# A change to a kernel

A Trainium2 kernel in Tile. Each change is traced through the code before it is run; then its result is given, and at the end why.

## The inputs

From the reference program:

~~~python
D_MODEL = 1024
BATCH = 1
SEQ = 256
DEPTH = 2
GRID_W = 64
CTX_LEN = 256
EPS = 1e-6
CONV_DIM = 512
CONV_K = 31
MLSTM_HEADS = 4
MLSTM_DIM = 1024
MLSTM_HEAD_DIM = MLSTM_DIM // MLSTM_HEADS
MLSTM_CHUNK = 64
M_INIT = -1e30
ATTN_HEADS = 8
ATTN_KV_HEADS = 2
ATTN_GROUP = ATTN_HEADS // ATTN_KV_HEADS
ATTN_HEAD_DIM = 64
ATTN_DIM = ATTN_HEADS * ATTN_HEAD_DIM
KV_DIM = ATTN_KV_HEADS * ATTN_HEAD_DIM
Q_BLOCK = 128
ROPE_THETA = 10000.0
D_FF = 2816
FFN_CONV_K = 3
N_BRANCH = 3
IN_SIZES = (2 * CONV_DIM, 3 * MLSTM_DIM, MLSTM_DIM, 4 * MLSTM_HEADS, ATTN_DIM, KV_DIM, KV_DIM, N_BRANCH * D_MODEL)
N_IN = sum(IN_SIZES)
HEAD_DIM = 64
ROT_DIM = HEAD_DIM // 4
ROPE_THETA_2 = 500000.0
DIFF_HEADS = 4
DIFF_VDIM = 2 * HEAD_DIM
SB_HEADS = 8
MOBA_HEADS = 8
MOBA_BLOCK = 256
MOBA_TOPK = 3
MOBA_Q_CHUNK = 64
FFN_DIM = 2816
NORM_EPS = 1e-6
DIFF_QK_W = DIFF_HEADS * 2 * HEAD_DIM
DIFF_W = DIFF_HEADS * DIFF_VDIM
SB_W = SB_HEADS * HEAD_DIM
MOBA_W = MOBA_HEADS * HEAD_DIM
def setup_inputs(seed=0):
    out = dict(first_inputs(seed))
    for name, value in second_inputs(seed + 1).items():
        if name != "x":
            out[name + "_2"] = value
    return out
def setup_inputs(seed=0):
    import zlib
    import numpy as np
    out = dict(_drawn_inputs(seed))
    spreads = {}
    factors = {'norm1_w': 4.37,
     'norm2_w': 4.007,
     'branch_gate_b': 8.0,
     'conv_dw_b': 3.169,
     'conv_ln_w': 6.954,
     'conv_ln_b': 5.573,
     'mlstm_norm_w': 8.0,
     'q_norm_w': 8.0,
     'k_norm_w': 8.0,
     'ffn_conv_b': 3.202,
     'diff_norm_g_2': 16.924,
     'g_ffn1_pre_2': 11.202,
     'g_ffn1_post_2': 22.498,
     'g_mix_post_2': 12.475,
     'g_ffn2_pre_2': 15.287,
     'g_ffn2_post_2': 30.911,
     'lam_q1_2': 2.833,
     'g_mix_pre_2': 3.004}
    for name, (base, spread) in spreads.items():
        noise = np.random.default_rng([zlib.crc32(name.encode()), seed]).standard_normal(out[name].shape)
        drawn = base * np.exp(spread * noise) if base else spread * noise
        out[name] = jnp.asarray(drawn.astype(out[name].dtype))
    for name, factor in factors.items():
        out[name] = (out[name] * factor).astype(out[name].dtype)
    return out
~~~

## The kernel

This version passes the check below. Parts that the changes do not touch are left out, as marked.

~~~python
import math
from contextlib import ExitStack, nullcontext
import numpy as np
import concourse.bass as bass
import concourse.tile as tile
from concourse import mybir
from concourse._compat import with_exitstack
import concourse._compat as _compat
def _warn_once_fixed(msg, *args, **kwargs):
    kwargs.pop("level", None)
    pass
_compat.warn_once_per_call_stack = _warn_once_fixed
_compat.log.warn_once_per_call_stack = _warn_once_fixed
try:
    import concourse.bass as _b
    _b.log.warn_once_per_call_stack = _warn_once_fixed
except Exception:
    pass
F32 = mybir.dt.float32
F32R = mybir.dt.float32r
AF = mybir.ActivationFunctionType
OP = mybir.AluOpType
AX = mybir.AxisListType
PSUM = bass.MemoryType.PSUM
P = 128
D = 1024
KD = D // P
DEPTH = 2
CTX = 256
SEQ = 256
TOK = CTX + SEQ
MH = 4
DFF = 2816
NF = DFF // P
EPS = 1e-6
WI_ORDER = 39
CH = 8
SP = 8
HALVES = np.arange(64).reshape(2, 32).T.reshape(-1)
FRONT = np.concatenate([np.arange(16).reshape(2, 8), np.arange(16, 64).reshape(8, 6).T]).T.reshape(-1)
def _chunks(n, size=CH):
    return [min(size, n - i) for i in range(0, n, size)]
ORDER = [(kind, h) for h in range(MH) for kind in "mc"]
# ... lines 44 to 65 left out
def _offsets(table, spec):
    o = 0
    for name, n in spec:
        table[name] = (o, n)
        o += n
    return o
# ... lines 72 to 77 left out
CST = {}
NCST = _offsets(CST, [
# ... lines 80 to 82 left out
def _blocks(w):
    k, n = w.shape[0] // P, w.shape[1] // P
    return w.reshape(k, P, n, P).transpose(2, 0, 1, 3)
def _fan(b, n):
    return np.concatenate([np.swapaxes(b[:n], 0, 1).reshape(-1, P, P), b[n:].reshape(-1, P, P)])
def _branch(wo, wg, group):
    both = [b.reshape(KD // group, -1, P, P) for b in (_blocks(wo), _blocks(wg))]
    return np.concatenate(both, axis=1)
def _pack(blocks, sizes):
    flat = blocks.reshape(-1, P, P)
    parts, i = [], 0
    for s in sizes:
        parts.append(flat[i:i + s].transpose(1, 0, 2).reshape(-1))
        i += s
    return np.concatenate(parts)
def _cols(v):
    return v.reshape(-1, P).transpose(1, 0)
# ... lines 100 to 102 left out
    def put(name, v):
        o, n = CST[name]
        c[:, o:o + n] = v
# ... lines 106 to 129 left out
def _layout(inp):
# ... lines 131 to 141 left out
    for l in range(DEPTH):
# ... lines 143 to 149 left out
        parts = [gates, ak[:, rows[:P]], av, aq[:, rows][:, head]]
# ... lines 151 to 174 left out
        p1.append(np.concatenate([
# ... lines 176 to 178 left out
            np.tile(a["q_norm_w"][l][HALVES], 2)[:, None], np.tile(a["k_norm_w"][l][HALVES], 2)[:, None],
# ... lines 180 to 193 left out
        parts = []
# ... lines 195 to 216 left out
class _Stream:
    def __init__(self, kb, ap, layer, sizes):
        self.kb = kb
        base = layer * sum(sizes) * P * P
        self.loads = []
        for s in sizes:
            self.loads.append((s, bass.AP(tensor=ap.tensor, offset=ap.offset + base, ap=[[s * P, P], [1, s * P]])))
            base += s * P * P
        self.raw, self.nraw, self.h, self.nh = None, 0, None, 0
    def take(self, width=1):
        if self.h is None or self.hp >= self.nh:
            if self.raw is None or self.rp >= self.nraw:
                self.nraw, src = self.loads.pop(0)
                self.raw, self.rp = self.kb.load(src, self.nraw * P), 0
            self.nh = min(SP, self.nraw - self.rp)
            self.h, self.l = self.kb.wsplit(self.raw[:, self.rp * P:(self.rp + self.nh) * P], self.nh * P)
            self.rp += self.nh
            self.hp = 0
        o = self.hp * P
        self.hp += width
        return self.h[:, o:o + width * P], self.l[:, o:o + width * P]
class _K:
    def __init__(self, ctx, tc, a):
        self.ctx, self.tc, self.nc, self.a = ctx, tc, tc.nc, a
        self.queues = {}
        self.extra, self.wturn = None, [0, 0]
        self.last_load = None
        self.nsplit, self.held = 0, None
        self.last_mm = None
        self.ada1 = False
    def act(self, out, in_, func, **kw):
        return self.nc.scalar.activation(out, in_, func, **kw)
    def stt(self, out, in0, s, in1, op0, op1):
        self.nc.vector.scalar_tensor_tensor(out, in0, s, in1, op0=op0, op1=op1)
    def tt(self, out, in0, in1, op):
        self.nc.vector.tensor_tensor(out, in0, in1, op=op)
    def ptt(self, out, in0, in1, op):
        self.nc.gpsimd.tensor_tensor(out, in0, in1, op=op)
    def ts(self, out, in0, s0, s1, op0, op1=None):
        if op1 is None:
            self.nc.vector.tensor_scalar(out, in0, s0, None, op0=op0)
        else:
            self.nc.vector.tensor_scalar(out, in0, s0, s1, op0=op0, op1=op1)
    def table(self, func):
        self.act(self.small(1), self.zeroc, func)
    def split(self, h, l, src):
        self.nc.scalar.copy(h, src)
        self.tt(l, src, h.bitcast(F32), OP.subtract)
    def more_weights(self, stack, name, raw, parts):
        self.extra = (stack.enter_context(self.tc.tile_pool(name=name, bufs=1)), raw, parts)
        stack.callback(setattr, self, "extra", None)
    def wslot(self, kind):
        both = [(self.wpool, 2 if kind else 3)]
        if self.extra:
            both.append((self.extra[0], self.extra[1 + kind]))
        i = self.wturn[kind] % sum(n for _, n in both)
        self.wturn[kind] += 1
        return both[0] if i < both[0][1] else both[1]
    def load(self, src, n):
        pool, bufs = self.wslot(0)
        raw = pool.tile([P, CH * P], F32, name="raw", bufs=bufs)
        self.last_load = self.nc.sync.dma_start(raw[:, :n], src).ins
        return raw
    def wsplit(self, raw, n):
        pool, bufs = self.wslot(1)
        h = pool.tile([P, SP * P], F32R, name="wh", bufs=bufs)
        l = pool.tile([P, SP * P], F32R, name="wl", bufs=bufs)
        self.nsplit += 1
        held = self.held and self.nsplit >= self.held[0]
        with self.tc.issue_after(self.held[1]) if held else nullcontext():
            self.split(h[:, :n], l[:, :n], raw)
        if held and self.nsplit > self.held[0] + 1:
            self.held = None
        return h, l
    def hold_splits(self, ins):
        self.held = self.nsplit + 2 + (self.extra[2] if self.extra else 0) - 0, ins.ins
    def warm(self, n):
        ps = self.aux(256)
        x = self.idle
        with self.tc.issue_after(self.last_mm) if self.last_mm else nullcontext():
            for _ in range(int(n)):
                self.last_mm = self.nc.tensor.matmul(ps[0:32], x, x[:, 0:1].to_broadcast([P, 256]), start=True, stop=True).ins
    def queue(self, name, interval, depth, *gens, early=True):
        q = self.queues.setdefault(name, {"credit": 0.0, "wait": [], "live": []})
        q["interval"], q["depth"] = interval, depth
        q["wait"] += [(g, early) for g in gens]
    def step(self, q):
        for item in list(q["live"]):
            if not self.run(item):
                q["live"].remove(item)
        if len(q["live"]) < q["depth"] and q["wait"]:
            item = q["wait"].pop(0)
            if self.run(item):
                q["live"].append(item)
    def run(self, item):
        gen, early = item
        with self.soon() if early else nullcontext():
            return next(gen, self) is not self
    def tick(self, us):
        for q in self.queues.values():
            if not q["wait"] and not q["live"]:
                q["credit"] = 0.0
                continue
            q["credit"] += us
            while q["credit"] >= q["interval"]:
                q["credit"] -= q["interval"]
                self.step(q)
    def flush(self, name):
        q = self.queues.get(name)
        while q and (q["wait"] or q["live"]):
            self.step(q)
    def lin(self, ps, st, xs, kt, cols=slice(None)):
        mm = self.nc.tensor.matmul
        xh, xl = xs
        for k in range(kt):
            h, l = st.take()
            mm(ps, h, xh[:, k, cols], start=k == 0, stop=False)
            mm(ps, h, xl[:, k, cols], start=False, stop=False)
            self.last_mm = mm(ps, l, xh[:, k, cols], start=False, stop=k == kt - 1).ins
        self.tick(kt * 3 * ps.shape[-1] / 2400.0)
    def lins(self, banks, st, xs, cols=slice(None)):
        mm = self.nc.tensor.matmul
        xh, xl = xs
        for k in range(KD):
            for bank in banks:
                for ps in bank:
                    h, l = st.take()
                    mm(ps, h, xh[:, k, cols], start=k == 0 and ps is bank[0], stop=False)
                    mm(ps, h, xl[:, k, cols], start=False, stop=False)
                    self.last_mm = mm(ps, l, xh[:, k, cols], start=False, stop=k == KD - 1 and ps is bank[-1]).ins
        self.tick(KD * 3 * sum(ps.shape[-1] for bank in banks for ps in bank) / 2400.0)
    def vmm(self, ps, xs, k, t0, w, start, stop):
        mm = self.nc.tensor.matmul
        xh, xl = xs[0][:, k, t0:t0 + P], xs[1][:, k, t0:t0 + P]
        mm(ps, xh, w[0], start=start, stop=False)
        mm(ps, xl, w[0], start=False, stop=False)
        mm(ps, xh, w[1], start=False, stop=stop)
    def mm3(self, o, w, x, start, stop):
        mm = self.nc.tensor.matmul
        mm(o, w[0], x[0], start=start, stop=False)
        mm(o, w[0], x[1], start=False, stop=False)
        mm(o, w[1], x[0], start=False, stop=stop)
    def banks(self, mm, aux):
        self.nmm, self.naux = mm, aux
        return self.tc.tile_pool(name="psum", bufs=1, space=PSUM)
    def mmt(self, n=512):
        t = self.psum.tile([P, 512], F32, name="mm", bufs=self.nmm)
        return t[:, :n]
    def tiles(self, n):
        t = self.mmt()
        return [t[:, i:i + n] for i in range(0, 512, n)]
    def aux(self, n=512):
        t = self.psum.tile([P, 512], F32, name="aux", bufs=self.naux)
        return t[:, :n]
    def tmp(self, n=512, name="t512", bufs=6):
        if name == "t512" and self.spare is not None:
            self.turn = (self.turn + 1) % (bufs + 1)
            if self.turn == 0:
                return self.spare.tile([P, 512], F32, name="spare", bufs=1)[:, :n]
        return self.tmpp.tile([P, 512], F32, name=name, bufs=bufs)[:, :n]
    def small(self, n, name="small"):
        t = self.smallp.tile([P, 16], F32, name=name, bufs=20)
        return t[:, :n]
    def pow_half(self, m):
        r = self.small(m.shape[-1])
        self.ptt(r, m, self.mhalf[:, :m.shape[-1]], OP.pow)
        return r
    def soon(self):
        return self.tc.high_priority(400)
    def token_sums(self, parts):
        nb = parts[0].shape[-1] // P
        pc = self.aux(nb)
        for i, ss in enumerate(parts):
            for b in range(nb):
                self.last_mm = self.nc.tensor.matmul(pc[:, b:b + 1], ss[:, b * P:(b + 1) * P], self.onec,
                                      start=i == 0 and b == 0, stop=i == len(parts) - 1 and b == nb - 1).ins
        return pc
    def spread(self, r):
        nb = r.shape[-1]
        pb = self.aux(nb * P)
        for b in range(nb):
            self.last_mm = self.nc.tensor.transpose(pb[:, b * P:(b + 1) * P], r[:, b:b + 1].to_broadcast([P, P]), self.ident).ins
        return pb
    def rstd(self, parts, inv, add=EPS):
        pc = self.token_sums(parts)
        m = self.small(pc.shape[-1])
        if isinstance(add, float):
            self.ts(m, pc, inv, add, OP.mult, OP.add)
        else:
            self.stt(m, pc, inv, add, OP.mult, OP.add)
        return self.pow_half(m), m
    def sumsq(self, tiles):
        n = tiles[0].shape[-1]
        ss = self.tmp(n, "ss", 2)
        for i, t in enumerate(tiles):
            if i == 0:
                self.act(ss, t, AF.Square)
            else:
                sq = self.tmp(n)
                self.act(sq, t, AF.Square)
                self.tt(ss, ss, sq, OP.add)
        return ss
    def setup(self):
        nc, tc, ctx, a = self.nc, self.tc, self.ctx, self.a
        c = self.cpool = ctx.enter_context(tc.tile_pool(name="cst", bufs=1))
        self.tmpp = ctx.enter_context(tc.tile_pool(name="tmp", bufs=2))
        self.spare = None
        self.smallp = ctx.enter_context(tc.tile_pool(name="small", bufs=2))
        self.wpool = ctx.enter_context(tc.tile_pool(name="w", bufs=1))
        cc = c.tile([P, 16], F32, name="cc")
        nc.scalar.dma_start(cc, a["cc"])
        self.cst1 = c.tile([P, NCST1], F32, name="cst1")
        self.consts(self.cst1, 0)
        self.p1 = c.tile([P, DEPTH * NPAR1], F32, name="p1")
        self.p2 = c.tile([P, DEPTH * NPAR2], F32, name="p2")
        self.mhalf = c.tile([P, 8], F32, name="mhalf")
        nc.gpsimd.memset(self.mhalf, -0.5)
        self.onec = self.ones[:, 0:1]
        self.selr = c.tile([P, 36], F32R, name="selr")
        self.idle = c.tile([P, 32], F32R, name="idle")
        self.zeroc = c.tile([P, 1], F32, name="zeroc")
        nc.gpsimd.memset(self.zeroc, 0.0)
        self.cpad = c.tile([P, KD, 32], F32, name="cpad")
        nc.gpsimd.memset(self.cpad, 0.0)
        for w in range(2):
            self.act(self.cpad[:, :, w], cc[:, w * 8:(w + 1) * 8], AF.Silu)
        self.mod = [c.tile([P, 48, 2], F32, name=f"mod{l}") for l in range(DEPTH)]
    def consts(self, tile_, first):
        n = tile_.shape[-1]
        for name, (o, w) in CST.items():
            if first <= o < first + n:
                setattr(self, name, tile_[:, o - first:o - first + w])
    def load_x(self):
        self.xx, xc = self.x_tiles(F32)
        self.x = (xc, self.xx)
        self.nc.sync.dma_start(self.xx, self.a["xT"][1])
        self.nc.sync.dma_start(xc, self.a["xT"][0])
    def x_tiles(self, ty):
        return self.cpool.tile([P, KD, SEQ], ty, name="xx"), self.xp.tile([P, KD, CTX], ty, name="xc")
    def load_consts(self):
        nc = self.nc
        nc.scalar.dma_start(self.cst1, self.a["cst"][:, :NCST1])
        nc.scalar.copy(self.selr, self.sel)
        nc.scalar.copy(self.idle, self.ident[:, 0:32])
        nc.scalar.dma_start(self.p1, self.a["par1"])
        nc.scalar.dma_start(self.p2, self.a["par2"])
    def par(self, l, name):
        o, n = PAR1[name]
        return self.p1[:, l * NPAR1 + o:l * NPAR1 + o + n]
    def par2(self, l, name):
        o, n = PAR2[name]
        return self.p2[:, l * NPAR2 + o:l * NPAR2 + o + n]
    def half_params(self):
        self.bgh, self.cwh, self.lnwh, self.lnbh, self.mnwh = [], [], [], [], []
        for l in range(DEPTH):
            for lst, name in ((self.bgh, "bgb"), (self.cwh, "cw"), (self.lnwh, "lnw"), (self.lnbh, "lnb"),
                              (self.mnwh, "mnw")):
                t = self.par(l, name)
                self.ts(t, t, 0.5, None, OP.mult)
                lst.append(t)
    def ada_group(self, l, g, pool, bufs=1):
        nc = self.nc
        ps = self.aux()
        for k, c in [(k, c) for k in range(KD) for c in range(2)]:
            src = self.a["ada"][l, k * P:(k + 1) * P, g * 2048:(g + 1) * 2048].rearrange("p (j c n) -> p j c n", j=4, c=2)
            raw = pool.tile([P, 4, 256], F32, name="araw", bufs=bufs)
            with self.tc.issue_after(self.last_load) if bufs == 1 else nullcontext():
                nc.sync.dma_start(raw, src[:, :, c, :])
            for j in range(4):
                nc.tensor.matmul(ps[32 * j:32 * j + 32, c * 256:(c + 1) * 256], self.cpad[:, k, :], raw[:, j, :],
                                 start=k + c == 0, stop=k + c == KD)
            if k < KD - 1 or c == 0:
                yield
        s = self.tmp()
        nc.scalar.copy(s, ps)
        yield
        pt = self.aux()
        for i in range(4):
            nc.tensor.transpose(pt[:, i * P:(i + 1) * P], s[:, i * P:(i + 1) * P], self.ident)
        ptv = pt.rearrange("p (i j r) -> p i j r", i=4, j=4)
        for j in range(4):
            o = 16 * g + 4 * j
            b = self.par(l, "adab")[:, o:o + 4]
            self.tt(self.mod[l][:, o:o + 4, :], ptv[:, :, j, 0:2], b[:, :, None].to_broadcast([P, 4, 2]), OP.add)
    def mod_scale(self, l, part, wname, name):
        s = self.cpool.tile([P, KD, 2], F32, name=name)
        m = self.mod[l][:, part * 8:(part + 1) * 8, :]
        w = self.par(l, wname)
        self.stt(s, m, 1.0, w[:, :, None].to_broadcast([P, KD, 2]), OP.add, OP.mult)
        return s
    def token_scale(self, parts, warm=True):
        if warm:
            self.warm(5)
        with self.soon():
            r, _ = self.rstd(parts, 1.0 / D)
        if warm:
            self.warm(9)
        with self.soon():
            rb = self.spread(r)
        if warm:
            self.warm(18)
        return rb
    def modnorm(self, l, scale, part_shift, segs, xs, rb):
        shift = self.mod[l][:, part_shift * 8:(part_shift + 1) * 8, :]
        with self.soon():
            for k in range(KD):
                nq = 256 * len(segs)
                v, w = self.tmp(nq), self.tmp(nq)
                for i, s in enumerate(segs):
                    c = slice(i * 256, (i + 1) * 256)
                    sc, sh = scale[:, k, 1 - s:2 - s], shift[:, k, 1 - s:2 - s]
                    self.tt(v[:, c], self.x[s][:, k, :], rb[:, c], OP.mult)
                    j = self.act(xs[0][:, k, c], v[:, c], AF.Identity, scale=sc, bias=sh)
                    if k == 6:
                        self.hold_splits(j)
                    self.nc.gpsimd.tensor_scalar(w[:, c], v[:, c], sc, sh, op0=OP.mult, op1=OP.add)
                self.tt(xs[1][:, k, :nq], w, xs[0][:, k, :nq].bitcast(F32), OP.subtract)
    def square(self, n, segs, parts):
        nq = 256 * len(segs)
        sq = self.tmp(nq, "ss", 2) if n in (0, KD - 1) else self.tmp(nq)
        for i, s in enumerate(segs):
            self.act(sq[:, i * 256:(i + 1) * 256], self.x[s][:, n, :], AF.Square)
        if n == 0 or n == KD - 1:
            parts.append(sq)
        else:
            self.ptt(parts[0], parts[0], sq, OP.add)
    def block1(self, l, parts):
        tc = self.tc
        segs = [0, 1] if l == 0 else [1]
        nq = 256 * len(segs)
        st = {k: _Stream(self, self.a["a_" + k], l, STREAMS1[k]) for k in STREAMS1}
        with ExitStack() as lay:
            if l == 0:
                ada = lay.enter_context(tc.tile_pool(name="ada", bufs=1))
            else:
                self.spare, self.turn = lay.enter_context(tc.tile_pool(name="spare", bufs=1)), 0
                lay.callback(setattr, self, "spare", None)
            xp = lay.enter_context(tc.tile_pool(name=f"xn{l}", bufs=1))
            xs = (xp.tile([P, KD, TOK], F32R, name="xh"), xp.tile([P, KD, TOK], F32R, name="xl"))
            with ExitStack() as ph:
                if l == 0:
                    rb = self.token_scale(parts, False)
                    with tc.tile_pool(name="ada0", bufs=1) as ap:
                        for _ in self.ada_group(0, 0, ap, 16):
                            pass
                else:
                    self.more_weights(ph, f"wm{l}", 0, 1)
                    rb = self.token_scale(parts)
                    if not self.ada1:
                        with tc.tile_pool(name="ada1", bufs=1) as ap:
                            for g in range(3):
                                for _ in self.ada_group(1, g, ap, 16):
                                    pass
                self.modnorm(l, self.mod_scale(l, 1, "n1", f"sc1_{l}"), 0, [0, 1], xs, rb)
                if l == 0 or not self.ada1:
                    self.half_params()
                    self.setup2()
                if l == 0:
                    self.queue("ada", 5.4, 1, self.ada_group(0, 1, ada), self.ada_group(0, 2, ada))
                parts = self.mixers(l, st, xs, segs, nq)
                self.flush("ada")
            with ExitStack() as ph:
                self.more_weights(ph, f"wf{l}", 2, 2)
                if l == 0:
                    self.ada1 = True
                    self.queue("ada", 7.0, 1, *[self.ada_group(1, g, ada) for g in range(3)])
                self.table(AF.Silu)
                self.modnorm(l, self.mod_scale(l, 4, "n2", f"sc2_{l}"), 3, segs, xs, self.token_scale(parts))
                parts = self.conv_ffn(l, st, xs, segs, nq)
                self.flush("ada")
                return parts
    def residual(self, ps, n, gate, l, segs, parts=None):
        g = self.mod[l][:, gate * 8:(gate + 1) * 8, :]
        for i, s in enumerate(segs):
            x = self.x[s][:, n, :]
            self.stt(x, ps[:, i * 256:(i + 1) * 256], g[:, n, 1 - s:2 - s], x, OP.mult, OP.add)
        if parts is not None:
            self.square(n, segs, parts)
    def out(self, st, as_, kt, gate, l, segs, last=True):
        nq = 256 * len(segs)
        parts = [] if last else None
        tiles = [(n,) for n in range(KD)] if nq == 512 else [(0, 1), (2, 3), (4, 5), (6,), (7,)]
        for ns in tiles:
            bank = self.mmt(len(ns) * nq)
            for i, n in enumerate(ns):
                self.lin(bank[:, i * nq:(i + 1) * nq], st, as_, kt)
            with self.soon():
                for i, n in enumerate(ns):
                    self.residual(bank[:, i * nq:(i + 1) * nq], n, gate, l, segs, parts)
        return parts
    def conv_ffn(self, l, st, xs, segs, nq):
        tc = self.tc
        ns = len(segs)
        fw = self.par(l, "fw").rearrange("p (j t) -> p j t", t=3)
        fb = self.par(l, "fb")
        halves = 2 if l == 0 else 1
        nh = NF // halves
        G = 512 // nq
        cols = slice(0, nq)
        with tc.tile_pool(name=f"ffn{l}", bufs=1) as fp:
            for hf in range(halves):
                a_ = (fp.tile([P, nh, nq], F32R, name="ah"), fp.tile([P, nh, nq], F32R, name="al"))
                ready = []
                for jj in range(nh):
                    j = hf * nh + jj
                    if not ready:
                        banks = [self.tiles(nq) for _ in range(2 if hf + jj == 0 else G % 2 + 1)]
                        if hf + jj == 0:
                            self.lins(banks, st["wup"], xs, cols)
                        ready = [ps for bank in banks for ps in bank]
                        if hf + jj:
                            for ps in ready:
                                self.lin(ps, st["wup"], xs, KD, cols)
                    us, ready = ready[:2], ready[2:]
                    with self.soon():
                        for part in range(2):
                            ps, c = us[part], part * NF + j
                            u = self.tmp(nq)
                            self.act(u, ps, AF.Identity, scale=fw[:, c, 1:2], bias=fb[:, c:c + 1])
                            pv = ps.rearrange("p (s n) -> p s n", s=ns)
                            uv = u.rearrange("p (s n) -> p s n", s=ns)
                            self.stt(uv[:, :, 1:], pv[:, :, :255], fw[:, c, 0:1], uv[:, :, 1:], OP.mult, OP.add)
                            self.stt(uv[:, :, :255], pv[:, :, 1:], fw[:, c, 2:3], uv[:, :, :255], OP.mult, OP.add)
                            us[part] = u
                        s = self.tmp(nq)
                        self.act(s, us[1], AF.Silu)
                        v = self.tmp(nq)
                        self.tt(v, us[0], s, OP.mult)
                        self.split(a_[0][:, jj, :], a_[1][:, jj, :], v)
                parts = self.out(st["wdn"], a_, nh, 5, l, segs, hf == halves - 1)
        return parts
    def mixers(self, l, st, xs, segs, nq):
        tc = self.tc
        G = 512 // nq
# ... lines 651 to 653 left out
        with ExitStack() as es:
            mp = es.enter_context(tc.tile_pool(name=f"mix{l}", bufs=1))
            hs = mp.tile([P, KD, nq], F32, name="hs")
            ao = mp.tile([P, 4, nq], F32, name="ao")
            cv = mp.tile([P, 4, nq], F32, name="cv")
            with tc.tile_pool(name=f"head{l}", bufs=1) as hp:
                rows = {"used": 0}
                ps = self.mmt(), self.mmt()
                self.lins([[t] for t in ps], st["wi"], xs)
                self.queue("gates", 1e6, 1, self.gates(l, ps[0], hp, rows, hs), early=bool(0))
                self.step(self.queues["gates"])
                kT = self.tmp(TOK)
                self.qk(l, ps[1], "knw", kT, hp)
                va = self.attn_v(st, xs, hp)
                for j in range(4):
# ... lines 669 to 671 left out
                    if j == 2:
                        self.step(self.queues["gates"])
                self.flush("qk")
                with self.soon():
                    kT = self.key_parts(kT, hp)
                for j in range(4):
                    for seg in segs:
                        self.queue("attn", (15.9 if l == 0 else 15) * slow, 2 if l == 0 else 1, self.attention(j, seg, seg * len(segs) // 2, kT, va, hp, ao))
                for kind, h in ORDER:
                    if kind == "m":
                        self.mlstm(l, h, st, xs, xq, segs, nq, rows, hp, hs)
                    else:
                        self.queue("conv", (6.4 if l == 0 else 8.7) * slow, 1,
                                   self.glu_conv(l, h, st, xq, segs, nq, mp, cv), early=False)
                self.queue("conv", (6.4 if l == 0 else 8.7) * slow, 1, self.conv_norm(l, nq, cv))
                for n in range(0, KD, G):
                    self.mlstm_gate(l, n, st, xq, nq, hs)
                for name in ("mlstm", "ogate", "attn"):
                    self.flush(name)
                if l == 0:
                    self.load_x()
            with tc.tile_pool(name=f"merge{l}", bufs=1) as gp:
                merged = gp.tile([P, KD, nq], F32, name="merged")
                for name, src, kt, b, first in (("wba", ao, 4, 2, True), ("wbc", cv, 4, 0, False),
                                                ("wbm", hs, 8, 1, False)):
                    if name == "wbc":
                        self.flush("conv")
                    bs = (gp.tile([P, KD, nq], F32R, name="bh"), gp.tile([P, KD, nq], F32R, name="bl"))
                    for k in range(kt):
                        self.split(bs[0][:, k, :], bs[1][:, k, :], src[:, k, :])
                    for n in range(0, KD, G):
# ... lines 703 to 707 left out
                        with self.soon():
# ... lines 709 to 714 left out
                            if first:
                                self.stt(m, t, 1.0, po, OP.add, OP.mult)
                            else:
                                u = self.tmp()
                                self.stt(u, t, 1.0, po, OP.add, OP.mult)
                                self.ptt(m, m, u, OP.add)
                ms = (gp.tile([P, KD, nq], F32R, name="bh"), gp.tile([P, KD, nq], F32R, name="bl"))
                for k in range(KD):
                    self.half_split(ms[0][:, k, :], ms[1][:, k, :], merged[:, k, :])
                return self.out(st["wo"], ms, KD, 2, l, segs)
    def half_split(self, h, l, src):
        self.act(h, src, AF.Copy, scale=0.5)
        self.stt(l, src, 0.5, h.bitcast(F32), OP.mult, OP.subtract)
    def gates(self, l, ps, hp, rows, hs):
        nc = self.nc
        gb = self.par(l, "gb")
        room = [hs[0:36].rearrange("p s n -> p (s n)")[:, i * TOK:(i + 1) * TOK] for i in range(hs.shape[2] // 64)]
        if l == 1:
            t = hp.tile([P, 4, 256], F32, name="mS1", bufs=1)
# ... lines 734 to 739 left out
        mn = self.tmp()
        self.ts(mn[f], ps[f], gb[f], 0.0, OP.add, OP.min)
        yield
        self.act(ab[f], ab[f], AF.Exp, scale=-1.0)
        self.act(ab[f], ab[f], AF.Ln, bias=self.onec[f])
        lf = room.pop()
        self.tt(lf, mn[f], ab[f], OP.subtract)
        fl = room.pop()
        ms = room.pop()
        sm = hp.tile([36, 2], F32, name="gsm")
        for t in (fl, ms, sm):
            nc.gpsimd.memset(t, 0.0)
        dirs = ((slice(0, 4), 1, 255), (slice(32, 36), -1, 0))
        def scan(out, d1, init, r, step, s, op):
            c = slice(s * 256, (s + 1) * 256)
            z = self.zeroc[r].to_broadcast([4, 256])
            nc.vector.tensor_tensor_scan(out[r, c][:, ::step], z, d1[r, c][:, ::step], init, op0=OP.add, op1=op)
        for r, step, end in dirs:
# ... lines 758 to 768 left out
        a1 = self.tmp(CTX)[0:36]
        self.ts(a1, av[:, :CTX], sm[:, 0:1], None, OP.add)
        yield
        pt = self.aux()
        idn = self.ident[0:36, 0:36]
        for i in range(10):
            src = av if i < 4 else a1 if i < 6 else m
            o = (i if i < 4 else i - 4 if i < 6 else i - 6) * P
            nc.tensor.transpose(pt[:, i * 36:(i + 1) * 36], src[:, o:o + P], idn)
        cols = hp.tile([P, 6, 36], F32, name="gcols")
        nc.scalar.copy(cols, pt[:, 0:216].rearrange("p (i r) -> p i r", r=36))
        em = hp.tile([P, 4, 36], F32, name="gem")
        self.act(em, pt[:, 216:360].rearrange("p (i r) -> p i r", r=36), AF.Exp, scale=-1.0)
        msr = hp.tile([100, TOK], F32R, name="msr")
        nc.gpsimd.tensor_copy(msr, self.zeroc[0:100].to_broadcast([100, TOK]))
        nc.scalar.copy(msr[0:36], ms)
        self.tt(msr[64:100], ms, msr[0:36].bitcast(F32), OP.subtract)
        rows.update(ms=msr, cols=cols, em=em)
    def qk(self, l, ps, wname, dst, hp):
        self.queue("qk", (7.0 if l == 0 else 5.4), 3, self.qk_norm(l, ps, wname, dst, hp))
    def qk_norm(self, l, ps, wname, dst, hp):
        nc = self.nc
# ... lines 791 to 793 left out
        self.act(sq, ps, AF.Square)
        self.act(dst, ps, AF.Copy, scale=self.par(l, wname))
        yield
        pc = self.aux(2 * nb)
# ... lines 798 to 814 left out
    def swap_rows(self, out, q, step):
        self.nc.sync.dma_start(out[0::step], q[1::step])
        self.nc.sync.dma_start(out[1::step], q[0::step])
    def rope(self, q, sw, cos, sin):
        t = self.tmp(q.shape[-1])
        u = self.tmp(q.shape[-1])
        w = q.shape[-1] // 256
        v = lambda z: z.rearrange("p (w n) -> p w n", w=w)
        b = lambda z: z[:, None, :].to_broadcast([P, w, 256])
        self.tt(v(t), v(sw), b(sin), OP.mult)
        self.ptt(v(u), v(q), b(cos), OP.mult)
        self.tt(q, u, t, OP.add)
    def attn_v(self, st, xs, hp):
        nc = self.nc
        ps = self.mmt()
        self.lin(ps, st["wi"], xs, KD)
        s = self.tmp()
        nc.scalar.copy(s, ps)
        pt = self.aux()
        for b in range(4):
            nc.tensor.transpose(pt[:, b * P:(b + 1) * P], s[:, b * P:(b + 1) * P], self.ident)
        v = hp.tile([P, 4, P], F32, name="va")
        nc.scalar.copy(v, pt.rearrange("p (b d) -> p b d", b=4))
        return v
# ... lines 839 to 855 left out
    def key_parts(self, k, hp):
        hh = [hp.tile([P, TOK], F32R, name=f"akh{kv}") for kv in range(2)]
        lo = hp.tile([P, TOK], F32R, name="akl")
        for kv in range(2):
            rw = slice(kv * 64, kv * 64 + 64)
            for o in (rw, slice(64 - kv * 64, 128 - kv * 64)):
                self.nc.scalar.copy(hh[kv][o], k[rw])
            self.tt(lo[rw], k[rw], hh[kv][rw].bitcast(F32), OP.subtract)
        return hh, lo
    def query_parts(self, q, hp):
        res = []
        for kv in range(2):
            rw, o = slice(kv * 64, kv * 64 + 64), slice(64 - kv * 64, 128 - kv * 64)
            t = hp.tile([P, 256], F32R, name=f"aq{kv}", bufs=1)
            self.nc.scalar.copy(t[rw], q[rw])
            self.tt(t[o], q[rw], t[rw].bitcast(F32), OP.subtract)
            res.append(t)
        return res
    def attention(self, j, seg, i, kT, va, hp, ao):
# ... lines 875 to 877 left out
        pT = hp.tile([P, 2, nb, 256], F32, name=f"pT{seg}", bufs=1)
        def probs(qt):
            ps = []
            for kv in range(2):
                rw = slice(kv * 64, kv * 64 + 64)
                s = self.aux(nk)
                c = slice(qt * P, (qt + 1) * P)
                nc.tensor.matmul(s, q[kv][:, c], kT[0][kv][:, :nk], start=True, stop=False)
                nc.tensor.matmul(s, q[kv][rw, c], kT[1][rw, :nk], start=False, stop=True)
                p, r = self.softmax_rows(s, nk, 0.125)
                nc.gpsimd.tensor_scalar(p, p, r, None, op0=OP.mult)
                ps.append(p)
            return ps
        def flip(qt, ps):
            for kv in range(2):
                t = self.aux(nk)
                for b in range(nb):
                    nc.tensor.transpose(t[:, b * P:(b + 1) * P], ps[kv][:, b * P:(b + 1) * P], self.ident)
                nc.scalar.copy(pT[:, kv, :, qt * P:(qt + 1) * P], t.rearrange("p (b q) -> p b q", b=nb))
# ... lines 897 to 910 left out
    def glu_conv(self, l, j, st, xs, segs, nq, hp, cv):
        nc = self.nc
        ns = len(segs)
        G = 512 // nq
# ... lines 915 to 921 left out
        g = hp.tile([P, ns, 286], F32, name="glu", bufs=2)
# ... lines 923 to 929 left out
    def conv_taps(self, l, j, g, c):
        w = self.cwh[l].rearrange("p (j t) -> p j t", t=31)
        for k in range(31):
            if k == 0:
                self.ts(c, g[:, :, 0:256], w[:, j, 0:1], self.par(l, "cb")[:, j:j + 1], OP.mult, OP.add)
            else:
                self.stt(c, g[:, :, k:k + 256], w[:, j, k:k + 1], c, OP.mult, OP.add)
            if k % 6 == 5:
                yield
    def conv_norm(self, l, nq, cv):
        nc = self.nc
        def total(get):
            s = self.tmp(nq, "ss", 2)
            self.ptt(s, get(0), get(1), OP.add)
            for j in (2, 3):
                self.ptt(s, s, get(j), OP.add)
            return s
# ... lines 947 to 959 left out
        r, _ = self.rstd([s], 1.0 / 512)
# ... lines 961 to 970 left out
    def mlstm(self, l, h, st, xs, xq, segs, nq, rows, hp, hs):
        nc = self.nc
        qT = [hp.tile([P, 2, nq], F32R, name="mq", bufs=1)]
        kT = [hp.tile([P, 2, TOK], F32R, name="mk", bufs=1)]
        v = [hp.tile([P, 4, 258], F32R, name="mv", bufs=2)]
# ... lines 976 to 982 left out
        else:
            qT.append(hp.tile([P, 2, nq], F32R, name="mql", bufs=1))
            kT.append(hp.tile([P, 2, TOK], F32R, name="mkl", bufs=1))
            v.append(hp.tile([P, 4, 256], F32R, name="mvl", bufs=2))
# ... lines 987 to 995 left out
        with self.soon():
            S = [self.mlstm_scores(seg, i * 256, qT, kT, hp) for i, seg in enumerate(segs)]
# ... lines 998 to 1013 left out
    def pair(self, st, x, n):
        if n == 256:
            bank = self.mmt()
            for q in (bank[:, :256], bank[:, 256:]):
                self.lin(q, st["wi"], x, KD)
            yield slice(0, 2), bank.rearrange("p (i n) -> p i n", i=2)
            return
        for i in range(2):
            q = self.mmt()
            self.lin(q, st["wi"], x, KD)
            yield slice(i, i + 1), q[:, None, :]
    def mlstm_gate(self, l, n, st, xq, nq, hs):
        G = 512 // nq
# ... lines 1027 to 1035 left out
        def finish():
            if n // 2 == 3:
                self.flush("mlstm")
            m = hs[:, n:n + G, :].rearrange("p g n -> p (g n)")
            self.tt(m, m, t, OP.mult)
            yield
        self.queue("ogate", (5.2 if l == 0 else 6.9), 1, finish())
    def mlstm_scores(self, seg, c0, qT, kT, hp):
        nc = self.nc
        nsb = 2 * seg + 2
        S = hp.tile([P, nsb, 256], F32, name=f"mS{seg}", bufs=1)
        for sb in range(0, nsb, 2):
            s = self.aux()
            for b in range(2):
                for i in range(2):
                    o, c = s[:, b * 256:(b + 1) * 256], slice((sb + b) * P, (sb + b + 1) * P)
                    self.mm3(o, [t[:, i, c] for t in kT], [t[:, i, c0:c0 + 256] for t in qT], i == 0, i == 1)
            nc.scalar.copy(S[:, sb:sb + 2, :], s.rearrange("p (b q) -> p b q", b=2))
        return S
    def mlstm_seg(self, h, seg, c0, nq, S, v, rows, hp, hs):
# ... lines 1056 to 1058 left out
        hh = hp.tile([P, 2, 256], F32, name="mh", bufs=2)
        T = self.mlstm_weights(0, h, seg, nsb, q0, S, rows, hp)
        yield
        self.mlstm_values(0, h, seg, nsb, T, v, hh, rows)
        T = self.mlstm_weights(1, h, seg, nsb, q0, S, rows, hp)
# ... lines 1064 to 1076 left out
        pt = self.aux()
# ... lines 1078 to 1082 left out
    def mlstm_weights(self, d, h, seg, nsb, q0, S, rows, hp):
# ... lines 1084 to 1089 left out
        E, H, L = [hp.tile([P, 4, 256], t, name="mE" + n, bufs=1)[:, :nsb] for t, n in ((F32, ""), (F32R, "h"), (F32R, "l"))]
# ... lines 1091 to 1117 left out
    def mlstm_values(self, d, h, seg, nsb, T, v, hh, rows):
# ... lines 1119 to 1122 left out
        pv = self.psum.tile([P, 2, 512], F32, name="pv", bufs=1)
# ... lines 1124 to 1140 left out
    def setup2(self):
        c = self.cpool
        self.halfpost, self.neglam, self.dgs = [], [], []
        for l in range(DEPTH):
            li = 0.8 - 0.6 * math.exp(-0.3 * l)
            hp = []
            for i, n in enumerate(("f1post", "f2post")):
                t = c.tile([P, KD], F32, name=f"hpost{l}{i}")
                self.ts(t, self.par2(l, n), 0.5, None, OP.mult)
                hp.append(t)
            self.halfpost.append(hp)
            dg = c.tile([P, 1], F32, name=f"dgs{l}")
            self.ts(dg, self.par2(l, "dg"), 1.0 - li, None, OP.mult)
            self.dgs.append(dg)
            pr = self.small(2)
            self.tt(pr, self.par2(l, "lq"), self.par2(l, "lk"), OP.mult)
            ps = self.aux(2)
            self.nc.tensor.matmul(ps, self.ones, pr, start=True, stop=True)
            e = self.small(2)
            self.act(e, ps, AF.Exp)
            nl = c.tile([P, 1], F32, name=f"neglam{l}")
            self.stt(nl, e[:, 1:2], li, e[:, 0:1], OP.subtract, OP.subtract)
            self.neglam.append(nl)
    def block2(self, layers):
        tc = self.tc
        with ExitStack() as es:
            bp = self.bp = es.enter_context(tc.tile_pool(name="b2", bufs=1))
            self.xs2 = [bp.tile([P, KD, SEQ], F32R, name=n) for n in ("xh2", "xl2")]
            self.sw, self.swturn = [bp.tile([P, 512], F32, name=f"sw{i}") for i in range(2)], 0
            for t in self.sw:
                self.nc.gpsimd.memset(t, 0.0)
            cst2 = bp.tile([P, NCST - NCST1], F32, name="cst2")
# ... lines 1173 to 1189 left out
    def advance(self, y, scale, gpre, func=None):
# ... lines 1191 to 1222 left out
        me = bp.tile([P, 2], F32, name="me", bufs=2)
        self.ts(me, m, EPS, None, OP.mult)
        rc = bp.tile([P, 2], F32, name="rc", bufs=2)
        self.nc.vector.tensor_copy(rc, r)
        row = bp.tile([P, SEQ], F32, name="row", bufs=2)
        self.nc.scalar.copy(row, self.spread(rc))
        return (xh, xl), row, rc, me
    def out_proj(self, st, as_, kt, add, gpost):
        y = self.bp.tile([P, KD, SEQ], F32, name="y")
# ... lines 1232 to 1252 left out
    def ffn2(self, l, su, sd, xin, tag, gpost):
        xs, row, _, me = xin
        with self.tc.tile_pool(name=f"ff{l}{tag}", bufs=1) as fp:
            as_ = (fp.tile([P, NF, SEQ], F32R, name="ah2"), fp.tile([P, NF, SEQ], F32R, name="al2"))
# ... lines 1257 to 1273 left out
    def mixer2(self, l, st, xin):
        nc, tc = self.nc, self.tc
        xs, row, rc, _ = xin
        with tc.tile_pool(name=f"mx{l}", bufs=1) as mp, ExitStack() as es:
            br = (mp.tile([P, 12, SEQ], F32R, name="brh"), mp.tile([P, 12, SEQ], F32R, name="brl"))
            ap = es.enter_context(tc.tile_pool(name=f"att{l}", bufs=1))
            merged = mp.tile([P, KD, SEQ], F32, name="merged2")
            row2 = row[:, None, :].to_broadcast([P, 2, SEQ])
            for g in range(3):
                v = ap.tile([P, 2, 512], F32, name="v2", bufs=2)
# ... lines 1284 to 1294 left out
                for i in range(4):
# ... lines 1296 to 1298 left out
                    qk = ap.tile([P, 2, SEQ], F32, name="qk2", bufs=8)
# ... lines 1300 to 1321 left out
            gp = es.enter_context(tc.tile_pool(name=f"mg{l}", bufs=1))
            ms = (gp.tile([P, KD, SEQ], F32R, name="mh2"), gp.tile([P, KD, SEQ], F32R, name="ml2"))
# ... lines 1324 to 1346 left out
    def causal_probs(self, qk, rw):
        res = []
        for qt in range(2):
            nk = (qt + 1) * P
            s = self.aux(nk)
            self.nc.tensor.matmul(s, qk[rw, 0, qt * P:(qt + 1) * P], qk[rw, 1, :nk], start=True, stop=True)
            res.append(self.softmax_rows(s, nk, 0.125, self.mneg[:, 256 - nk:]))
        return res
    def probs_T(self, ps, ap):
        nc = self.nc
        t = self.aux(384)
        nc.tensor.transpose(t[:, 0:P], ps[0], self.ident)
        nc.tensor.transpose(t[:, P:2 * P], ps[1][:, 0:P], self.ident)
        nc.tensor.transpose(t[:, 2 * P:], ps[1][:, P:], self.ident)
        w = ap.tile([P, 384], F32, name="wT", bufs=2)
        nc.scalar.copy(w, t)
        return w
    def pv(self, o, v, w):
        mm = self.nc.tensor.matmul
        mm(o, v(0), w[:, 0:256], start=True, stop=False)
        mm(o[:, P:], v(1), w[:, 256:], start=False, stop=True)
    def rope2(self, qk):
        sw = self.sw[self.swturn % len(self.sw)]
        self.swturn += 1
        q = qk.rearrange("p w n -> p (w n)")
        self.swap_rows(sw, q, 8)
        yield
        self.rope(q, sw, self.cos2, self.sin2)
    def diff_head(self, l, i, qk, v, hh, hl, ap):
        nc = self.nc
        yield from self.rope2(qk)
# ... lines 1378 to 1398 left out
        r, _ = self.rstd([sq], 1.0 / P)
        yield
        self.tt(t, t, self.spread(r), OP.mult)
        self.split(hh, hl, t)
    def moba_heads(self, i, qk, v, hh, hl, ap):
        nc = self.nc
        yield from self.rope2(qk)
        yield
        def probs(m):
            ps = self.causal_probs(qk, slice(m * 64, m * 64 + 64))
            for p, r in ps:
                nc.gpsimd.tensor_scalar(p, p, r, None, op0=OP.mult)
            return [p for p, _ in ps]
# ... lines 1412 to 1423 left out
    def sb_heads(self, pair, v, ap):
        nc = self.nc
        mm = nc.tensor.matmul
        zs = ap.tile([P, 4, 384], F32, name="sbz", bufs=1)
        a = ap.tile([P, 4, 384], F32, name="sba", bufs=1)
        for j, (i, qk, _, _) in enumerate(pair):
# ... lines 1430 to 1445 left out
        for j in range(4):
            R = self.aux(384)
# ... lines 1448 to 1456 left out
        for j, (i, _, hh, hl) in enumerate(pair):
# ... lines 1458 to 1462 left out
    def strict(self, t):
        for v in (t[:, :, 0:P], t[:, :, 2 * P:]):
            self.nc.gpsimd.affine_select(out=v, in_=v, pattern=[[0, 4], [1, P]], compare_op=OP.is_gt, fill=0.0,
                                         base=0, channel_multiplier=-1)
@with_exitstack
def tile_two_blocks(ctx: ExitStack, tc: tile.TileContext, a, out, stages=(0, 1, 2, 3)):
# ... lines 1469 to 1471 left out
    with tc.tile_pool(name="xc", bufs=1) as k.xp, k.banks(3, 3) as k.psum:
# ... lines 1473 to 1476 left out
        parts = []
# ... lines 1478 to 1490 left out
def kernel(**inputs):
# ... lines 1492 to 1496 left out
    for name, v in _layout(inputs).items():
        arrays[f"in_{name}_dram"] = v
        args[name] = nc.dram_tensor(f"in_{name}_dram", v.shape, mybir.dt.from_np(v.dtype), kind="ExternalInput").ap()
    out = nc.dram_tensor("out_0_dram", (P, KD, SEQ), F32, kind="ExternalOutput").ap()
# ... lines 1501 to 1506 left out
~~~

## The check

Each version is built for the chip and then run in the instruction-level simulator with its race detector on. The run must end, and the outputs must be finite and agree with the reference within bounds. A version can fail by a data race, a semaphore race, a deadlock, NaN or inf, wrong values, a read of memory that it has not written, or a refusal by the build. The simulator fills memory that was never written with NaN and refuses most reads of bytes that still belong to an earlier tile. Tile gives a tile its slot at its first write; tiles of one tag take their slots in the order in which the code first writes them, while other ready work may be reordered; a deadlock over slots is found when the kernel is built.

## Change 1, to the kernel above

~~~diff
--- before.py
+++ after.py
@@ -441,6 +441,7 @@
         for w in range(2):
             self.act(self.cpad[:, :, w], cc[:, w * 8:(w + 1) * 8], AF.Silu)
         self.mod = [c.tile([P, 48, 2], F32, name=f"mod{l}") for l in range(DEPTH)]
+        nc.gpsimd.memset(self.mod[-1], 0.0)
     def consts(self, tile_, first):
         n = tile_.shape[-1]
         for name, (o, w) in CST.items():
@@ -498,6 +499,38 @@
             o = 16 * g + 4 * j
             b = self.par(l, "adab")[:, o:o + 4]
             self.tt(self.mod[l][:, o:o + 4, :], ptv[:, :, j, 0:2], b[:, :, None].to_broadcast([P, 4, 2]), OP.add)
+    def ada_parts(self, l, parts, pool):
+        nc = self.nc
+        for part in parts:
+            sets = (0,) if l == DEPTH - 1 and part > 1 else (0, 1)
+            acc = [pool.tile([P, D], F32, name=f"aacc{w}") for w in sets]
+            raws = [None] * KD
+            def fetch(k):
+                raws[k] = pool.tile([P, D], F32, name="arow", bufs=2)
+                with self.tc.issue_after(self.last_load):
+                    nc.sync.dma_start(raws[k], self.a["ada"][l, k * P:(k + 1) * P, part * D:(part + 1) * D])
+            fetch(0)
+            yield
+            for k in range(KD):
+                if k + 1 < KD:
+                    fetch(k + 1)
+                for w in sets:
+                    c = self.cpad[:, k, w:w + 1]
+                    if k == 0:
+                        self.ts(acc[w], raws[k], c, None, OP.mult)
+                    else:
+                        self.stt(acc[w], raws[k], c, acc[w], OP.mult, OP.add)
+                    yield
+            n = len(sets)
+            pt = self.aux(KD * n)
+            for j in range(KD):
+                for w in sets:
+                    nc.tensor.matmul(pt[:, j * n + w:j * n + w + 1], acc[w][:, j * P:(j + 1) * P], self.onec,
+                                     start=True, stop=True)
+            o = part * KD
+            b = self.par(l, "adab")[:, o:o + KD]
+            self.tt(self.mod[l][:, o:o + KD, 0:n], pt.rearrange("p (j w) -> p j w", w=n),
+                    b[:, :, None].to_broadcast([P, KD, n]), OP.add)
     def mod_scale(self, l, part, wname, name):
         s = self.cpool.tile([P, KD, 2], F32, name=name)
         m = self.mod[l][:, part * 8:(part + 1) * 8, :]
@@ -546,9 +579,7 @@
         nq = 256 * len(segs)
         st = {k: _Stream(self, self.a["a_" + k], l, STREAMS1[k]) for k in STREAMS1}
         with ExitStack() as lay:
-            if l == 0:
-                ada = lay.enter_context(tc.tile_pool(name="ada", bufs=1))
-            else:
+            if l == 1:
                 self.spare, self.turn = lay.enter_context(tc.tile_pool(name="spare", bufs=1)), 0
                 lay.callback(setattr, self, "spare", None)
             xp = lay.enter_context(tc.tile_pool(name=f"xn{l}", bufs=1))
@@ -564,22 +595,19 @@
                     rb = self.token_scale(parts)
                     if not self.ada1:
                         with tc.tile_pool(name="ada1", bufs=1) as ap:
-                            for g in range(3):
-                                for _ in self.ada_group(1, g, ap, 16):
-                                    pass
+                            for _ in self.ada_parts(1, range(6), ap):
+                                pass
                 self.modnorm(l, self.mod_scale(l, 1, "n1", f"sc1_{l}"), 0, [0, 1], xs, rb)
                 if l == 0 or not self.ada1:
                     self.half_params()
                     self.setup2()
-                if l == 0:
-                    self.queue("ada", 5.4, 1, self.ada_group(0, 1, ada), self.ada_group(0, 2, ada))
                 parts = self.mixers(l, st, xs, segs, nq)
-                self.flush("ada")
             with ExitStack() as ph:
                 self.more_weights(ph, f"wf{l}", 2, 2)
                 if l == 0:
                     self.ada1 = True
-                    self.queue("ada", 7.0, 1, *[self.ada_group(1, g, ada) for g in range(3)])
+                    ada = ph.enter_context(tc.tile_pool(name="ada1", bufs=1))
+                    self.queue("ada", 5.4, 1, self.ada_parts(1, range(6), ada))
                 self.table(AF.Silu)
                 self.modnorm(l, self.mod_scale(l, 4, "n2", f"sc2_{l}"), 3, segs, xs, self.token_scale(parts))
                 parts = self.conv_ffn(l, st, xs, segs, nq)
@@ -692,6 +720,9 @@
                     self.load_x()
             with tc.tile_pool(name=f"merge{l}", bufs=1) as gp:
                 merged = gp.tile([P, KD, nq], F32, name="merged")
+                if l == 0:
+                    ada = gp
+                    self.queue("ada", 3.0, 1, self.ada_parts(0, range(2, 6), ada))
                 for name, src, kt, b, first in (("wba", ao, 4, 2, True), ("wbc", cv, 4, 0, False),
                                                 ("wbm", hs, 8, 1, False)):
                     if name == "wbc":
@@ -721,6 +752,7 @@
                 ms = (gp.tile([P, KD, nq], F32R, name="bh"), gp.tile([P, KD, nq], F32R, name="bl"))
                 for k in range(KD):
                     self.half_split(ms[0][:, k, :], ms[1][:, k, :], merged[:, k, :])
+                self.flush("ada")
                 return self.out(st["wo"], ms, KD, 2, l, segs)
     def half_split(self, h, l, src):
         self.act(h, src, AF.Copy, scale=0.5)
~~~

### Trace

1. The diff in order.
 - `setup`: a GpSimd memset of `self.mod[-1]`, [P, 48, 2] in SBUF.
 - New `ada_parts`: tags `aacc0`/`aacc1` (one slot each) and `arow` (two slots), 4 KiB each; one `aux` bank per part; sync DMAs of [128, 1024]; DVE accumulation; PE matmuls with one output column; an add into `self.mod[l]`.
 - `block1`: the layer-wide `ada` pool goes, and `if l == 1` keeps `spare`.
 - The `not self.ada1` fallback uses `ada_parts`. The layer 0 queue and flush around `mixers` go. A pool `ada1` is opened in the FFN stage for layer 1's six parts.
 - `mixers`: layer 0's parts 2 to 5 are queued on `gp`, with a flush before `self.out`.

2. Index mapping. The old code writes `o = 16 * g + 4 * j` plus i, and feature (16g + 4j + i)·128 + p lands there, because `src` has j blocks of 512 columns and the transposes cut them by 128. The new code reads columns `part * D:(part + 1) * D` and writes `o = part * KD` plus j, so feature part·1024 + j·128 + p goes to column part·8 + j. Part 2, j 0: feature 2048, column 16; the old g=1, j=0, i=0 gives the same. Part 5, j 7: column 47, the last of 48. `adab` is sliced by the same columns. The mapping agrees.

3. Arithmetic. Trip k=0: `acc[w] = raws[0] * cpad[:, 0, w]`; k=3: `raws[3] * c + acc`; k=7 is the last. `acc[p, f]` is then the sum over k of ada[k·128+p, f]·silu(c)[k·128+p]. The matmul computes lhsT.T @ rhs with lhsT `acc[w][:, j*P:(j+1)*P]` and `onec`, so output partition m is the sum over p for feature j·128+m. `onec` is a column of `ones`, used for the same purpose in `token_sums`. Everything stays fp32, so only the rounding changes.

4. Is any mod column read before it is written? Layer 0: `ada_group(0, 0, ap, 16)` gives columns 0 to 15, parts 0 and 1, ahead of the first `modnorm`. Gate 2 is read in `self.out(st["wo"], ms, KD, 2, l, segs)`, directly behind `self.flush("ada")`. Parts 3, 4 and 5 are read later still. The printed merge lines before the flush read no mod; lines 703-714 are partly hidden, but the printed products there use `t` and `po`. In the old code those lines also came before the final flush of that queue.

5. Layer 1: `sets` is (0,) for part > 1. Reads use `1 - s:2 - s`; s=1 gives index 0, s=0 gives index 1. Layer 1 has `segs = [1]`, except the first `modnorm` with `[0, 1]`, which uses parts 0 and 1, where both sets are computed. Does anything read index 1 of part 4? `mod_scale` takes the whole [P, 8, 2]. The memset of `self.mod[-1]` has filled those bytes with 0.0, so the result is finite and its index 1 is never applied. Tile orders the memset before the DVE writes of the same tile.

6. PSUM. For two sets `pt` is 16 columns, index j·2 + w; for one set 8 columns, index j. Every matmul has `start=True, stop=True`, so each start clears the whole bank's bits. Could that lose an earlier column? The Trainium skill's PSUM page states that `first_mm` clears bits, not data, and no column is accumulated a second time. All columns are written before the add reads them. The bank is the tile's own, and the tile dependency separates PE writes from the DVE read.

7. Operand rules. `stt(acc, raws[k], c, acc, ...)` has two SBUF tensors and a pointer scalar, all starting at partition 0, so the different-quadrant hang does not arise. Output equals in1 at identical addresses and the fp32 pass reads each element before replacing it. The final `tt` has one PSUM input, `pt`, and one SBUF broadcast. With n=1 the shapes are [P, 8, 1] on all three operands. GpSimd touches only SBUF.

8. Slots, run by hand. `fetch(0)` takes arow slot 0; trip 0 fetches row 1 into slot 1; trip 1 fetches row 2 and needs row 0 released, whose reads for both sets came earlier in the code. Trip 6 fetches row 7 after row 5's reads. The next part's row 0 needs row 6 released, also already read. `aacc0` is rewritten at k=0 of the next part; the previous part's matmuls precede it. `aux` is taken, filled and read with no yield between, so no bank is held over a yield; the old generator held one throughout.

9. Can `issue_after(self.last_load)` close a cycle? The edge goes from an earlier-traced sync DMA to a later one on the same engine. That load waits on weight slots freed by splits and matmuls, which were traced without needing a later arow. Every dependence points forward in code order. `last_load` is set by then, since the stream loads come first. The closure `fetch` sees the current part's `raws`.

10. Generator and pool lifetimes. Four parts with 1 + 16 yields make 68 yields; `flush` steps until wait and live lists are empty, inside `with ... as gp`. Layer 1: parts 0, 1 yield 17 each, parts 2 to 5 yield 9 each; `self.flush("ada")` after `conv_ffn` sits inside `ph`, which owns pool `ada1`. Layer 1's first `modnorm` comes after. The removed flush after `mixers` has no pending item left to finish: for layer 0 the inner flush emptied the queue, for layer 1 none is queued there.

11. Space. The merge stage: `merged` 16 KiB, `bh`/`bl` 32 KiB, new tiles 16 KiB, in all 64 KiB. The closed `head0` pool stood in the same place; its printed tiles alone (mq, mk 8; mv about 8; mE 12; pT 12; mS 6; mh 4; keys, queries, va, msr about 12) come to about 62 KiB, beside the 4 KiB `ada` that is now gone. The FFN stage: `wf0` 24, `ada1` 16, `ah`/`al` 44, in all 84 KiB, against `mix0` (about 36 KiB) plus `head0` (about 62). Both stay below the earlier peak.

12. Leftovers. `spare` for layer 1 keeps its lines. `half_params` does not scale `adab`. No remaining printed line uses the removed `ada` pool. Hidden parts of `mixers` and `tile_two_blocks` are not guessed at.

13. Weighing. No step leaves a fault open. The riskiest new access is `mod_scale`'s read of layer 1's uncomputed index 1, closed by `nc.gpsimd.memset(self.mod[-1], 0.0)`; next is gate 2 in layer 0, closed by the flush before `self.out`. The forecast is that the version passes.

Verdict before the run: it passes the check (chance of passing: 88 in 100).

### Result

The version passed the check. It also gave the right result on a Trainium2 chip.

## Why change 1 passed

A near version read memory that it had not written, or went out of bounds:

~~~text
RuntimeError: Attempt to read data for sbuf tensor mod1_83 (id: 16) accessed memory that's partially uninitialized
~~~

From that version to this one:

~~~diff
--- before.py
+++ after.py
@@ -442,4 +442,5 @@
             self.act(self.cpad[:, :, w], cc[:, w * 8:(w + 1) * 8], AF.Silu)
         self.mod = [c.tile([P, 48, 2], F32, name=f"mod{l}") for l in range(DEPTH)]
+        nc.gpsimd.memset(self.mod[-1], 0.0)
     def consts(self, tile_, first):
         n = tile_.shape[-1]
~~~

The weakest place is layer 1's modulation tile. For `l == DEPTH - 1 and part > 1`, `sets` is `(0,)`, so the final add writes only `self.mod[l][:, o:o + KD, 0:n]` with n = 1. Index 1 of parts 2 to 5 is never computed.

`mod_scale(l, 4, "n2", ...)` still reads `self.mod[l][:, part * 8:(part + 1) * 8, :]`, both indices of columns 32 to 39. The line `nc.gpsimd.memset(self.mod[-1], 0.0)` fills them first. The resulting scale for index 1 is finite and unused: the FFN stage of layer 1 runs with `segs = [1]`, so `1 - s:2 - s` selects index 0. Zero therefore never enters a result.

The near version lacks exactly that memset, and its run stopped at a read of `mod1_83` that was "partially uninitialized". The message names the tensor but not the reading instruction; `mod_scale` for part 4 is the likely reader. The deciding rule is the checker's: a VectorE read of bytes never written is refused, even when their value is not used later.

In the kernel before the change, `ada_group` wrote `self.mod[l][:, o:o + 4, :]` from `ptv[:, :, j, 0:2]`, both indices, so no fill was needed.

The trace in hindsight. The forecast was right. Step 5 decided it: it found that layer 1 leaves index 1 of the later parts uncomputed, that `mod_scale` reads it anyway, and that the memset closes the read. The near version's message supports this. The yield counts (68 for layer 0; 17 and 9 per part for layer 1), the column mapping, the two-slot rotation and the 64 and 84 KiB sums recount correctly. The pass settles step 11's question of whether the pools fit, where the sum took `pT` at 12 KiB although its `nb` is left out, and step 9's question of a cycle through `issue_after`. Step 4 leaned on partly hidden merge lines.

To carry over. When a change stops computing part of a tile, look for readers that still take the whole slice, even if the extra values are never used, and find the line that writes those bytes first.
